# A change to a kernel

A Trainium2 kernel in raw Bass. Each change is traced through the code before it is run; then its result is given, and at the end why.

## The inputs

From the reference program:

~~~python
D_MODEL = 1024
BATCH = 1
SEQ = 1024
DEPTH = 2
GRID_W = 64
CTX_LEN = 256
NORM_EPS = 1e-6
ROPE_BASE = 10000.0
Q_BLOCK = 128
MLA_HEADS = 6
MLA_Q_RANK = 256
MLA_KV_RANK = 128
MLA_NOPE = 64
MLA_ROPE = 32
MLA_V = 64
MLA_WIDTH = MLA_HEADS * MLA_V
MLA_SCALE = (MLA_NOPE + MLA_ROPE) ** -0.5
SWA_HEADS = 6
SWA_KV_HEADS = 2
SWA_REP = SWA_HEADS // SWA_KV_HEADS
SWA_HEAD_DIM = 64
SWA_WINDOW = 128
SWA_WIDTH = SWA_HEADS * SWA_HEAD_DIM
SWA_SCALE = SWA_HEAD_DIM ** -0.5
CONV_CH = 256
CONV_K = 3
MIX_WIDTH = MLA_WIDTH + SWA_WIDTH + CONV_CH
IN_SPLITS = (MLA_Q_RANK, MLA_KV_RANK, MLA_ROPE, SWA_WIDTH, SWA_KV_HEADS * SWA_HEAD_DIM, SWA_KV_HEADS * SWA_HEAD_DIM, CONV_CH, CONV_CH, CONV_CH)
IN_WIDTH = sum(IN_SPLITS)
N_EXPERTS = 16
EXPERT_FF = 512
EC_CAPACITY_FACTOR = 2
N_MOD = 6
DEPTH_2 = 1
CHUNK = 64
PLE_DIM = 256
ROPE_THETA = 10000.0
GLA_HEADS = 4
GLA_WIDTH = D_MODEL // 2
GLA_DK = GLA_WIDTH // 2 // GLA_HEADS
GLA_DV = GLA_WIDTH // GLA_HEADS
GLA_GATE_RANK = 16
def setup_inputs(seed=0):
    out = dict(first_inputs(seed))
    for name, value in second_inputs(seed + 1).items():
        if name != "x":
            out[name + "_2"] = value
    return out
def setup_inputs(seed=0):
    import zlib
    import numpy as np
    out = dict(_drawn_inputs(seed))
    spreads = {}
    factors = {'norm1_g': 4.116,
     'mla_q_norm_g': 8.0,
     'mla_kv_norm_g': 8.0,
     'swa_sink': 8.0,
     'norm2_g': 4.761,
     'b_a_2': 2.957,
     'lam_q2_2': 8.0,
     'lam_k2_2': 8.0,
     'norm_ple_2': 3.056}
    for name, (base, spread) in spreads.items():
        noise = np.random.default_rng([zlib.crc32(name.encode()), seed]).standard_normal(out[name].shape)
        drawn = base * np.exp(spread * noise) if base else spread * noise
        out[name] = __import__('jax').numpy.asarray(drawn.astype(out[name].dtype))
    for name, factor in factors.items():
        out[name] = (out[name] * factor).astype(out[name].dtype)
    return out
~~~

## The kernel

This version passes the check below. Parts that the changes do not touch are left out, as marked.

~~~python
from contextlib import ExitStack, contextmanager
import math
import numpy as np
import concourse.bass as bass
from concourse import mybir
F32 = mybir.dt.float32
F32R = mybir.dt.float32r
BF16 = mybir.dt.bfloat16
U32 = mybir.dt.uint32
I32 = mybir.dt.int32
ALU = mybir.AluOpType
ACT = mybir.ActivationFunctionType
AX = mybir.AxisListType
P = 128
D = 1024
KD = D // P
NCTX, NLAT = 256, 1024
NT = NCTX + NLAT
TT = NT // P
CT = NCTX // P
EPS = 1e-6
LAYERS = 2
NE, FF = 16, 512
CAP_L, CAP_C = 2 * NLAT // NE, 2 * NCTX // NE
SLOTS = CAP_L + CAP_C
# ... lines 26 to 30 left out
NTS = NT + 4
XT0 = 0
HT0 = XT0 + KD * NTS
# ... lines 34 to 40 left out
def flat(ap):
    return ap.rearrange("p a n -> p (a n)")
class Links:
    def __init__(self, eng, sem):
        self.eng, self.sem, self.n, self.base = eng, sem, 0, 0
# ... lines 46 to 58 left out
        self.psum = ctx.enter_context(nc.psum_tensor("psum", [P, 8 * 512], F32))
        self.bank = [self.psum[:, 512 * b:512 * (b + 1)] for b in range(8)]
# ... lines 61 to 65 left out
        self.ident = const("ident", [P, P])
        self.ones = const("ones", [P, P])
# ... lines 68 to 79 left out
    def at(self, off, *shape, dt=F32):
        n = math.prod(shape)
        assert off + n <= ARENA, (off, shape)
        for r0, r1 in ((XT0, HT0), (HT0, PR0), (PR0, ARENA)):
            if dt == F32 and r0 <= off and off + n <= r1:
                start, size = r0, r1 - r0
                break
        else:
            head = off % 8
            start, size = off - head, head + n
        key = (start, size, dt)
        if dt != F32 or key not in self.tensors:
            name = f"words{start}_{len(self.tensors)}"
            self.tensors[key if dt == F32 else name] = t = self.nc.alloc_sbuf_tensor_at(
                name, [P, size], dt, offset=self.arena_at + 4 * start)
        else:
            t = self.tensors[key]
        v = t[:, off - start:off - start + n]
        if len(shape) == 2:
            v = v.rearrange("p (a b) -> p a b", a=shape[0])
        if len(shape) == 3:
            v = v.rearrange("p (a b c) -> p a b c", a=shape[0], b=shape[1])
        return v
# ... lines 103 to 107 left out
        mine, before = self.pools[self.turn % 2], self.pools[(self.turn + 1) % 2]
# ... lines 109 to 121 left out
def linear(k, M, KT, chunks, w_tile, rhs, evac, engines, wide=P, wring=FREE0, before=None, more=None):
    C = len(chunks)
# ... lines 124 to 185 left out
def pick(T, m, t0, n, rows=slice(0, P)):
# ... lines 187 to 195 left out
    def __init__(self, k, l, sem, ring, rows, banks, columns, groups, slots=4):
# ... lines 197 to 208 left out
        for kt in range(KD):
# ... lines 210 to 227 left out
        link = Links(dve, self.own)
# ... lines 229 to 231 left out
        at = l * 6 * KD
# ... lines 233 to 306 left out
            dve.tensor_scalar(k.negsink[:, :], k.vec[:, k.v["sink"]:k.v["sink"] + 6 * LAYERS], -1.0, None, ALU.mult)
# ... lines 308 to 312 left out
class Norm:
    def __init__(self, k, sem, src, dst, KT, chunks, gain, shift, at_, width=D, each=False, parts=None,
                 parked=None, banks=range(8)):
# ... lines 316 to 347 left out
        for c, (t0, n, kts) in enumerate(work):
# ... lines 349 to 354 left out
        for c, (t0, n, kts) in enumerate(self.work if self.parts else []):
# ... lines 356 to 364 left out
    def sums(self, pe, c):
        if c < len(self.work):
            k, (t0, n, kts) = self.k, self.work[c]
            for s, kt in enumerate(kts, self.upto[c]):
                pe.wait_ge(self.squared, s + 1)
                pe.matmul(k.bank[self.banks[c]][:, 0:n], k.ones[:, :], self.sq[:, s % 4, 0:n],
                          start=(kt == kts[0]), stop=(kt == kts[-1])).then_inc(self.summed, 1)
# ... lines 372 to 376 left out
        link = Links(dve, self.own)
        for c, (t0, n, kts) in enumerate(self.work):
# ... lines 379 to 405 left out
        t0, n = self.chunks[c]
# ... lines 407 to 412 left out
        for c, (t0, n) in enumerate(self.chunks):
# ... lines 414 to 416 left out
        for c, (t0, n) in enumerate(self.chunks):
# ... lines 418 to 421 left out
        for c, (t0, n) in enumerate(self.chunks):
# ... lines 423 to 432 left out
class Scaled:
    EARLY = 5
    def __init__(self, k, sem, src, chunks, gain, parts, ring, r, banks, first=None, width=D, slots=8, place=lambda c, kt: KD * c + kt + 1):
        self.RING, self.place = slots, place
# ... lines 437 to 440 left out
        self.hi_set, self.lo_set, self.squared, self.paired, self.summed, self.meaned, self.rooted, self.r_set, self.own = [sem() for _ in range(9)]
    def his(self, act, c, kts):
        t0, n = self.chunks[c]
        for kt in kts:
            act.activation(self.parts[0](kt, t0, n), self.src(kt, t0, n), ACT.Copy, scale=self.gain(kt, t0)).then_inc(self.hi_set, 1)
    def los(self, dve, c, kts):
        t0, n = self.chunks[c]
        for kt in kts:
            dve.wait_ge(self.hi_set, self.place(c, kt))
            dve.scalar_tensor_tensor(self.parts[1](kt, t0, n), self.src(kt, t0, n), self.gain(kt, t0),
                                     self.parts[0](kt, t0, n).bitcast(F32), ALU.mult, ALU.subtract).then_inc(self.lo_set, 1)
    def squares(self, act, c):
        t0, n = self.chunks[c]
# ... lines 454 to 461 left out
        for c, (t0, n) in enumerate(self.chunks):
# ... lines 463 to 466 left out
    def sums(self, pe, c):
        t0, n = self.chunks[c]
        if self.banks[c] in self.banks[:c] and not self.first:
            pe.wait_ge(self.meaned, self.banks.index(self.banks[c]) + 1)
        for w in range(self.sums_of):
            for p in range(KD // 2):
                s = KD // 2 * (self.sums_of * c + w) + p
                pe.wait_ge(self.paired, s + 1)
                pe.matmul(self.k.bank[self.banks[self.sums_of * c + w]][:, 0:n], self.k.ones[:, :],
                          self.sq[:, 2 * s % self.RING, 0:n], start=(p == 0), stop=(p == KD // 2 - 1)).then_inc(self.summed, 1)
    def means(self, dve, c):
        t0, n = self.chunks[c]
        dve.wait_ge(self.summed, KD // 2 * self.sums_of * (c + 1))
        bank = lambda w: self.k.bank[self.banks[self.sums_of * c + w]][:, 0:n]
        link = self.link(dve)
# ... lines 482 to 488 left out
    def link(self, dve):
        if self.linked is None:
            self.linked = Links(dve, self.own)
        return self.linked
    def roots(self, act, c):
        t0, n = self.chunks[c]
# ... lines 495 to 498 left out
    def inverses(self, dve, c):
        t0, n = self.chunks[c]
        for w in reversed(range(self.sums_of)):
            r = (self.r[w] if self.first else self.r)[:, t0:t0 + n]
            dve.wait_ge(self.rooted, self.sums_of * c + self.sums_of - w)
            dve.reciprocal(r, r).then_inc(self.r_set, 1)
    def wait_r(self, eng, c):
        eng.wait_ge(self.r_set, self.sums_of * (c + 1))
def scaled_linear(k, M, w_tile, scaled, wring, whi, evict, act_work=None, dve_work=None, sync_work=None, pe_work=None):
    raw, lo, hi = k.at(wring, 2, D), k.part(wring, 2, D), k.part(whi, 2, D)
    with k.stage() as (block, sem):
        loaded, full, free = sem(2), sem(4), sem(4)
        w_hi, w_lo, sent = sem(), sem(), sem()
        S = scaled(sem)
        C = len(S.chunks)
# ... lines 514 to 569 left out
        def _(dve):
            def split(n):
                dve.wait_ge(w_hi, n + 1)
                dve.tensor_tensor(lo[:, n % 2, :], raw[:, n % 2, :], hi[:, n % 2, :].bitcast(F32), ALU.subtract).then_inc(w_lo, 1)
# ... lines 574 to 598 left out
def split_linear(k, M, KT, chunks, w_tile, x, evac, engines, wring, make=None, before=None, beside=None, whi=None, wide=P):
    C, W = len(chunks), KT * wide
    raw, lo = k.at(wring, 2, W), k.part(wring, 2, W)
    hi = k.part(wring + 2 * W if whi is None else whi, 2, W)
    with k.stage() as (block, sem):
# ... lines 604 to 668 left out
        def _(dve):
            def split(n):
                dve.wait_ge(w_hi, n + 1)
                dve.tensor_tensor(lo[:, n % 2, :], raw[:, n % 2, :], hi[:, n % 2, :].bitcast(F32), ALU.subtract).then_inc(w_lo, 1)
# ... lines 673 to 677 left out
TAB0 = SV0 + 2 * NT
def prepare(k, l, with_ctx):
    PR = k.at(PR0, 15, NT)
    MIX = k.at(HT0, KD, NT)
    SV = k.at(SV0, NT // P * 2, P)
    cos, sin = k.at(TAB0, NLAT), k.at(TAB0 + NLAT, NLAT)
    mcos, msin = k.at(TAB0 + 2 * NLAT, NLAT), k.at(TAB0 + 3 * NLAT, NLAT)
    swap, tmp = k.at(TAB0 + 4 * NLAT, P), k.at(TAB0 + 4 * NLAT + P, 2, 512)
    tmpm = k.at(TAB0 + 4 * NLAT + P + 1024, NLAT)
# ... lines 687 to 689 left out
    with k.stage() as (block, sem):
# ... lines 691 to 696 left out
        def _(pe):
# ... lines 698 to 702 left out
            for g in range(3):
                pe.wait_ge(used, g + 1)
                for t in range(4 * g, min(4 * g + 4, NT // P)):
                    mm = pe.transpose(k.bank[g][:, (t % 4) * P:(t % 4) * P + P], PR[:, SVT, t * P:(t + 1) * P], k.ident[:, :])
                mm.then_inc(tfull, 1)
        @block.scalar
        def _(act):
            for g in range(3):
                act.wait_ge(tfull, g + 1)
                n = min(4, NT // P - 4 * g)
                act.activation(SV[:, 8 * g:8 * g + 2 * n, 0:64], k.bank[g][:, 0:n * P].rearrange("p (a b) -> p a b", b=64), ACT.Copy)
        @block.gpsimd
        def _(pool):
            pool.memset(SV[:, :, 64:P], 1.0)
# ... lines 717 to 719 left out
            for f in range(2):
                pool.wait_ge(y, f + 1)
                t0 = seq[0][0]
                pool.tensor_tensor(MIX[:, 6 + f, t0:NT], PR[:, CU + f, t0:NT], PR[:, CB + f, t0:NT], ALU.mult)
# ... lines 724 to 744 left out
                    link(dve.tensor_scalar(yy[:, t0:t0 + ln], zz[:, t0:t0 + ln], taps(1, f), None, ALU.mult))
                    link(dve.scalar_tensor_tensor(yy[:, t0 + 1:t0 + ln], zz[:, t0:t0 + ln - 1], taps(0, f),
                                                  yy[:, t0 + 1:t0 + ln], ALU.mult, ALU.add))
                    ins = dve.scalar_tensor_tensor(yy[:, t0:t0 + ln - 1], zz[:, t0 + 1:t0 + ln], taps(2, f),
                                                   yy[:, t0:t0 + ln - 1], ALU.mult, ALU.add)
                    if n == len(seq) - 1:
                        ins.then_inc(y, 1)
def window_attention(k, l, with_ctx):
# ... lines 753 to 771 stand in the diff
    tokens = lambda kind, b: (NCTX if kind else 0) + P * b
    band = lambda b: list(range(max(b - 1, 0), min(b + 2, NB)))
# ... lines 774 to 782 stand in the diff
        def _(pe):
            def scores(u):
                kind, b, h = units[u]
                g, f, n = h % 2, h // 2, u // H
                if h == 0:
                    if n == 0:
                        pe.wait_ge(blank, 2)
                    pe.wait_ge(k_lo, 2 * piece(u))
                    pe.wait_ge(q_lo, 2 * n + 2)
# ... lines 792 to 796 left out
                if kind:
# ... lines 798 to 802 left out
                for c0, k0, n_, ts in todo:
                    hide = [(c0 + P * x, masks[y]) for x, y in enumerate(ts) if y in masks]
                    pe.matmul(S[:, c0:c0 + n_], q2, keys[:, g, k0:k0 + n_], start=True, stop=False, skip_group_check=True)
                    mm = pe.matmul(S[:, c0:c0 + n_], q2, klo[:, g, k0:k0 + n_], start=False, stop=not hide, skip_group_check=True)
                    for c1, mask in hide:
                        mm = pe.matmul(S[:, c1:c1 + P], idb, mask, start=False, stop=True, skip_group_check=True)
                mm.then_inc(s_full, 1)
            def turned(u):
                pe.wait_ge(p_set, u + 1)
                if u:
                    pe.wait_ge(pt_a, u)
                    pe.wait_ge(pt_b, second(u)) if second(u) else None
                for t in range(tiles(u)):
                    mm = pe.transpose(k.bank[4 + t // 4][:, (t % 4) * P:(t % 4 + 1) * P], pr[:, u % 2, t * P:(t + 1) * P], k.ident[:, :])
                    if t == min(4, tiles(u)) - 1 or t == 4:
# ... lines 818 to 836 stand in the diff
                turned(u)
# ... lines 838 to 843 stand in the diff
        def _(pool):
            for g in range(2):
                pool.memset(klo[half(1 - g), g, :].bitcast(F32), 0.0).then_inc(blank, 1)
        @block.scalar
        def _(act):
            def keys_of(n):
                t0, nt = pieces[n]
                for g in range(2):
                    for r in (g, 1 - g):
                        ins = act.activation(keys[half(r), g, t0:t0 + nt], PR[half(g), SK, t0:t0 + nt], ACT.Copy)
                    ins.then_inc(k_hi, 1)
            def queries(n):
                if n >= 2:
                    act.wait_ge(s_full, H * (n - 1))
                t0 = tokens(*blocks[n])
# ... lines 859 to 874 stand in the diff
            if len(pieces) > 1:
# ... lines 876 to 890 stand in the diff
            def keys_of(n):
                t0, nt = pieces[n]
                for g in range(2):
                    dve.wait_ge(k_hi, 2 * n + g + 1)
                    dve.tensor_tensor(klo[half(g), g, t0:t0 + nt], PR[half(g), SK, t0:t0 + nt], keys[half(g), g, t0:t0 + nt].bitcast(F32),
                                      ALU.subtract).then_inc(k_lo, 1)
            def queries(n):
                t0 = tokens(*blocks[n])
                for g in range(2):
                    dve.wait_ge(q_hi, 2 * n + g + 1)
                    dve.tensor_tensor(qs[g][half(1 - g), n % 2, :, :], PR[half(g), SQ:SQ + 3, t0:t0 + P],
                                      qs[g][half(g), n % 2, :, :].bitcast(F32), ALU.subtract).then_inc(q_lo, 1)
            def maxima(u):
                h = units[u][2]
                dve.wait_ge(s_full, u + 1)
# ... lines 906 to 924 stand in the diff
                keys_of(1)
            maxima(1)
            for u in range(N):
                if tiles(u) > 4:
                    dve.wait_ge(t_full, count_t(u) + 2)
                    if u >= 2:
                        dve.wait_ge(pv_done, u - 1)
# ... lines 932 to 942 stand in the diff
    PR = k.at(PR0, 15, NT)
    QT, KT, V = k.at(XT0, 6, NT), k.at(KT0, 6, NT), k.at(V0, NT // P * 6, P)
    o = V0 + 6 * NT
    wk, wq, wv = k.at(o, 3, P), k.at(o + 384, 6, 2, P), k.at(o + 1920, 384)
    table, tmp = k.at(o + 2304, NLAT), k.at(o + 2304 + NLAT, 3, 512)
    latents = [(NCTX, 512), (NCTX + 512, 512)]
    items = [("k", t, t0, n) for t in range(3) for t0, n in [(0, NCTX)] + latents]
    items += [("q", h, t0, n) for h in range(6) for t0, n in ([(0, NCTX)] if with_ctx else []) + latents]
    items += [("v", t, t * P, P) for t in range(NT // P)]
    rotated = [x for x, (kind, _, t0, _) in enumerate(items) if kind == "q" and t0 >= NCTX]
    takes = lambda eng, x: {"k": True, "q": eng == "act" or x in rotated, "v": (items[x][1] % 2 == 0) == (eng == "act")}[items[x][0]]
    upto = lambda eng, x: sum(takes(eng, y) for y in range(x + 1))
    with k.stage() as (block, sem):
# ... lines 956 to 964 left out
        def _(pe):
            for x, (kind, m, t0, n) in enumerate(items):
                bank = k.bank[x % 8]
                if kind != items[x - 1][0] or x == 0:
                    pe.wait_ge({"k": k_in, "q": q_in, "v": v_in}[kind], 16)
# ... lines 970 to 972 left out
                if kind == "k":
                    pe.matmul(bank[:, 0:n], wk[:, m, :], PR[:, CKV, t0:t0 + n], start=True, stop=True).then_inc(full, 1)
                elif kind == "q":
# ... lines 976 to 982 left out
        def _(act):
            for x, (kind, m, t0, n) in enumerate(items):
# ... lines 985 to 988 left out
                if kind == "k":
                    ins = act.activation(KT[0:64, 2 * m, t0:t0 + n], bank[0:64, 0:n], ACT.Copy)
                elif kind == "q":
# ... lines 992 to 1000 left out
        def _(dve):
            for x, (kind, m, t0, n) in enumerate(items):
# ... lines 1003 to 1006 left out
                if kind == "k":
                    dve.tensor_copy(KT[0:64, 2 * m + 1, t0:t0 + n], bank[64:P, 0:n]).then_inc(out["dve"], 1)
                elif kind == "q":
# ... lines 1010 to 1019 left out
        def _(pool):
            pool.memset(V[:, :, 64:P], 1.0).then_inc(ones_set, 1)
            pool.wait_ge(ones_set, 1)
            for y, x in enumerate(rotated):
                kind, m, t0, n = items[x]
# ... lines 1025 to 1027 left out
def latent_attention(k, l, with_ctx):
    QT, KT, V, MIX = k.at(XT0, 6, NT), k.at(KT0, 6, NT), k.at(V0, NT // P * 6, P), k.at(HT0, KD, NT)
    H, R, LAG, ROW = 6, 4, 2, MLA_ROW
# ... lines 1031 to 1033 left out
    pt, rec = k.at(o, R, 512), k.at(o + R * 512, 512)
    pm, mx = k.at(o + (R + 1) * 512, 3, 4, 4), k.at(o + (R + 1) * 512 + 48, 3, 4)
    one = k.at(o + (R + 1) * 512 + 64, NT)
    units = []
# ... lines 1038 to 1040 left out
    N = len(units)
# ... lines 1042 to 1044 left out
        h, t0, n, keys = units[u]
# ... lines 1046 to 1062 left out
    with k.stage() as (block, sem):
        hi_set, lo_act, lo_set, one_set, a_full, a_max, m_set, m_full, m_row = [sem() for _ in range(9)]
        c_full, p_set, d_done, rec_set, o_out, own = [sem() for _ in range(6)]
        @block.tensor
        def _(pe):
            def rough(p):
                u, q, c0, n = pieces[p]
# ... lines 1070 to 1095 left out
            def values(x):
                u, t = steps[x]
                h, t0, n, keys = units[u]
                if t == 0 and u >= 2:
                    pe.wait_ge(o_out, 2 * (u - 1))
# ... lines 1101 to 1119 left out
        def _(act):
# ... lines 1121 to 1135 left out
            for x in range(len(steps)):
# ... lines 1137 to 1141 left out
                act.activation(pt[:, x % R, 0:n], k.bank[C_BANK[x % 2]][:, 0:n], ACT.Exp, scale=MLA_SCALE).then_inc(p_set, 1)
# ... lines 1143 to 1147 left out
        def _(pool):
            pool.memset(one[ROW:ROW + 1, :], 1.0).then_inc(one_set, 1)
            pool.wait_ge(one_set, 1)
            for h in range(1, H):
# ... lines 1152 to 1155 left out
                pool.tensor_tensor(k_lo[0:96, h % 2, :], KT[0:96, h, :], k_hi[0:96, h % 2, :].bitcast(F32), ALU.subtract).then_inc(lo_set, 1)
                pool.tensor_tensor(q_lo[0:96, h % 2, first:NT], QT[0:96, h, first:NT], q_hi[0:96, h % 2, first:NT].bitcast(F32),
                                   ALU.subtract).then_inc(lo_set, 1)
        @block.vector
        def _(dve):
            link = Links(dve, own)
            def maximum(p):
                u, q, c0, n = pieces[p]
# ... lines 1164 to 1166 left out
                dve.reduce_max(pm[:, u % 3, q, c0 // 512:c0 // 512 + 1], k.bank[S_BANK[p % 3]][:, 0:n], AX.X).then_inc(a_max, 1)
# ... lines 1168 to 1174 left out
            def outputs(u, half):
                h, t0, n, keys = units[u]
                c = slice(half * n // 2, (half + 1) * n // 2)
                bank = k.bank[O_BANK[u % 2]]
                dve.wait_ge(d_done, begin[u + 1])
                dve.reciprocal(rec[0:64, c], bank[64:P, c]).then_inc(rec_set, 1)
                dve.wait_ge(rec_set, 2 * u + half + 1)
                dve.tensor_tensor(MIX[64 * (h % 2):64 * (h % 2) + 64, h // 2, t0 + c.start:t0 + c.stop], bank[0:64, c], rec[0:64, c],
                                  ALU.mult).then_inc(o_out, 1)
            first = 0 if with_ctx else NCTX
            dve.wait_ge(hi_set, 1)
            dve.tensor_tensor(k_lo[0:96, 0, :], KT[0:96, 0, :], k_hi[0:96, 0, :].bitcast(F32), ALU.subtract).then_inc(lo_set, 1)
            dve.wait_ge(hi_set, 2)
            dve.tensor_tensor(q_lo[0:96, 0, first:NT], QT[0:96, 0, first:NT], q_hi[0:96, 0, first:NT].bitcast(F32),
                              ALU.subtract).then_inc(lo_set, 1)
# ... lines 1190 to 1203 left out
def mixed(k, l, with_ctx):
    XT, MIX = k.at(XT0, KD, NT), k.at(HT0, KD, NT)
# ... lines 1206 to 1210 left out
    residual(k, KD, KD, chunks, lambda m: tile_of(k.a["w_o"][l], m), parts, lambda m, t0: mod(k, l, 2, m, t0), parked,
             make=lambda sem: Parts(k, sem, MIX, KD, chunks, parts), beside=rest if l == 0 else None)
# ... lines 1213 to 1216 left out
def residual(k, M, KT, chunks, w_tile, rhs, gate, before=None, wring=FREE0, make=None, put=None, beside=None):
    XT = k.at(XT0, KD, NT)
# ... lines 1219 to 1238 left out
        t0 = chunks[0][0]
# ... lines 1240 to 1242 left out
def project_in(k, l, with_ctx):
    X, PR, MIX = k.at(XN0, KD, NT), k.at(PR0, 15, NT), k.at(HT0, KD, NT)
# ... lines 1245 to 1247 left out
    SV = k.at(SV0, NT // P * 2, P)
# ... lines 1249 to 1251 left out
    tmp, zeros, bias = k.at(o + NT + 4 * D, NLAT), k.at(SEL0 - D, D), k.at(o + NT + 4 * D + NLAT, 15, 2)
# ... lines 1253 to 1260 left out
    M = len(order)
# ... lines 1262 to 1264 left out
    tokens = [0 if with_ctx or n < 4 else NCTX for n in range(M)]
    first = 0 if with_ctx else NCTX
    q_parts = [(0, NCTX), (NCTX, 512), (NCTX + 512, 512)] if with_ctx else [(NCTX, 512), (NCTX + 512, 512)]
    at = {m: n for n, m in enumerate(order)}
# ... lines 1269 to 1272 left out
    with k.stage() as (block, sem):
# ... lines 1274 to 1279 left out
        S = Scaled(k, sem, lambda kt, t0, n: X[:, kt, t0:t0 + n], ALL, gain, parts, PR0, r, (6, 7, 6), slots=16,
                   place=lambda c, kt: 2 * kt + c + 1 if c < 2 else 2 * KD + kt + 1)
# ... lines 1282 to 1297 left out
        def _(pe):
            def sums(n):
                if n in (KV_SUMS, KV_SUMS + 1):
                    pe.wait_ge(kv_sq, 1)
                    if n == KV_SUMS:
                        for c in (1, 2):
                            t0, nt = ALL[c]
                            pe.matmul(k.bank[5 + c][:, 0:nt], k.ones[:, :], square[:, t0:t0 + nt], start=True, stop=True).then_inc(kv_sum, 1)
                    else:
                        pe.wait_ge(kv_mean, 2)
                        pe.matmul(k.bank[6][:, 0:NCTX], k.ones[:, :], square[:, 0:NCTX], start=True, stop=True).then_inc(kv_sum, 1)
                if n == TURN:
                    pe.wait_ge(ready, at[SVT] + 1)
                    for g in range(3):
                        if g == 0:
                            pe.wait_ge(kv_mean, 3)
                        if g == 2:
                            pe.wait_ge(own_sv, 1)
                        for t in range(4 * g, min(4 * g + 4, NT // P)):
                            mm = pe.transpose(k.bank[6 + g % 2][:, (t % 4) * P:(t % 4) * P + P], PR[:, SVT, t * P:(t + 1) * P], k.ident[:, :])
                        mm.then_inc(turned, 1)
                if n in (Q_SUMS, Q_SUMS + 1):
                    pe.wait_ge(q_sq, 2)
                    for c, (t0, nt) in enumerate(q_parts):
                        if (c < 2) != (n == Q_SUMS):
                            continue
                        if c < 2:
                            pe.wait_ge(own_sv, 3)
                        else:
                            pe.wait_ge(q_mean, 1)
                        for f, q in enumerate((square, square2)):
                            mm = pe.matmul(k.bank[6 + c % 2][:, 0:nt], k.ones[:, :], q[:, t0:t0 + nt], start=(f == 0), stop=(f == 1))
                        mm.then_inc(q_sum, 1)
# ... lines 1331 to 1545 left out
    with_ctx = l < LAYERS - 1
# ... lines 1547 to 1555 left out
def route(k, l, with_ctx):
    X, Y = k.at(XT0, KD, NT), k.at(HT0, KD, NT)
# ... lines 1558 to 1571 left out
    tiles = list(range(0 if with_ctx else CT, NT // P))
# ... lines 1573 to 1578 left out
    SUM, AFF, BACK, LISTS = 3, 2, 2, (4, 5, 3)
    ROW = (7, 0, 1)
    with k.stage() as (block, sem):
        ld, flip_in, sq_set, wp_set, shb_set, sh_full, sh_out, summed, part_set, folded = [sem() for _ in range(10)]
        meaned, rooted, r_set, y_set, row_full, row_out, added, fold_set = [sem() for _ in range(8)]
        sent = sem(3)
        sub, ex, aff, afft, top, back, own, late, turned = [sem() for _ in range(9)]
# ... lines 1586 to 1603 left out
        def _(pe):
# ... lines 1605 to 1626 left out
            def fold_part(c):
                which, t0, nt = chunks[c]
                pe.wait_ge(part_set, c + 1)
                for x in range(nt // P):
                    t = t0 // P + x
                    mm = pe.matmul(k.bank[SUM][:, 32 * t:32 * t + 32], parts[:, c, x * P:(x + 1) * P], fold, start=True, stop=True,
                                   skip_group_check=True)
                return mm
            def affinities():
                pe.wait_ge(aff, 1)
                for t in tiles:
                    rr = ctx_rows if t < CT else half_rows[(t - CT) // 4]
                    c0 = (t if t < CT else (t - CT) % 4) * P
# ... lines 1640 to 1697 left out
            mm.then_inc(back, 1)
        @block.scalar
        def _(act):
# ... lines 1701 to 1703 left out
            def store(m):
                act.wait_ge(added, m + 1)
                act.dma_start(rowsv[tiles[m]], rows[m % 3]).then_inc(sent[m % 3], 16)
            def row(m):
                if m == 0:
                    act.wait_ge(r_set, 1)
# ... lines 1710 to 1731 left out
            act.activation(sm[:, t_first:, :], sm[:, t_first:, :], ACT.Exp).then_inc(ex, 1)
# ... lines 1733 to 1755 left out
        def _(dve):
# ... lines 1757 to 1765 left out
            for w in range(len(sets)):
                dve.tensor_copy(shb[:, w], k.mods[:, shift0:shift0 + KD, w:w + 1].to_broadcast([P, KD, P])).then_inc(shb_set, 1)
            link(dve.tensor_tensor(fold, k.ident[:, 0:32], k.ident[:, 32:64], ALU.add))
            link(dve.tensor_tensor(fold, fold, k.ident[:, 64:96], ALU.add))
            dve.tensor_tensor(fold, fold, k.ident[:, 96:128], ALU.add).then_inc(fold_set, 1)
# ... lines 1771 to 1778 left out
            sums = k.bank[SUM][:, 32 * t_first:32 * NT // P].rearrange("p (t e) -> p t e", e=32)
            dve.tensor_scalar(r.rearrange("p (t a) -> p t a", a=1), sums[:, :, NE:NE + 1], 1.0 / D, EPS, ALU.mult, ALU.add).then_inc(meaned, 1)
            link(dve.tensor_copy(flat(cst), k.bank[SUM][:, 320:320 + 2 * NE]))
            dve.wait_ge(rooted, 1)
            dve.reciprocal(r, r).then_inc(r_set, 1)
            dve.wait_ge(r_set, 1)
# ... lines 1785 to 1789 left out
            dve.tensor_tensor(s, s, wide(st[:, 0, 0:n]), ALU.subtract).then_inc(sub, 1)
# ... lines 1791 to 1815 left out
            dve.wait_ge(back, 1)
# ... lines 1817 to 1826 left out
def experts(k, l, with_ctx):
    ring = k.at(HT0, 2, 12 * 1024)
    o = HT0 + 24 * 1024
    W = SLOTS if with_ctx else CAP_L
    side = (0, 1) if with_ctx else (1, 0)
    xg, xc = k.at(o, 2, D), k.at(o + 2 * D, 2, D)
# ... lines 1833 to 1841 left out
    groups = [(g, min(per, KD - g)) for g in range(0, KD, per)]
# ... lines 1843 to 1853 left out
    cslot = [slots[0:CAP_C, 2 + j:3 + j].bitcast(U32) for j in range(2)]
    lout, cout = slots[:, 4:5].bitcast(U32), slots[0:CAP_C, 5:6].bitcast(U32)
# ... lines 1856 to 1860 left out
    with k.stage() as (block, sem):
# ... lines 1862 to 1866 left out
        t_full, x_act, x_dve, gu_full, silu, hid_in, y_full, y_act, y_dve, yt_set = [sem() for _ in range(10)]
# ... lines 1868 to 1884 left out
        def _(pool):
# ... lines 1886 to 1891 left out
            def gather(e, j, steady):
                if steady:
                    pool.wait_ge(t_full, len(groups) * (e - 1))
# ... lines 1895 to 1899 left out
                if with_ctx:
                    hold(pool)
                    pool.tensor_copy(cslot[j], rc[0:CAP_C, sl(e)]).then_inc(idx_set, 1)
                    pool.wait_ge(idx_set, 2 * e + 2)
                    hold(pool)
                    pool.indirect_dma_start(xc[0:CAP_C, j, :], None, k.rows, bass.IndirectOffsetOnAxis(ap=cslot[j], axis=0)).then_inc(gc_in[j], 16)
            gather(0, 0, False)
            def body(i, first, last):
                for j in range(2):
# ... lines 1909 to 1920 left out
                    if with_ctx:
# ... lines 1922 to 1925 left out
                        pool.tensor_copy(cout, rc[0:CAP_C, sl(e)]).then_inc(out_idx, 1)
                        pool.wait_ge(out_idx, 2 * e + 2)
                        hold(pool)
                        pool.indirect_dma_start(acc, bass.IndirectOffsetOnAxis(ap=cout, axis=0), yc[0:CAP_C, j, :], None,
# ... lines 1930 to 1935 left out
        def _(pe):
            def transposes(e, i, j, steady):
                pe.wait_ge(g_in[j], 16 * i + 16)
                if with_ctx:
                    pe.wait_ge(gc_in[j], 16 * i + 16)
                for g, (k0, kn) in enumerate(groups):
                    if steady:
                        if g in GA:
                            pe.wait_ge(x_act, len(GA) * (e - 1) + GA.index(g) + 1)
                        else:
                            pe.wait_ge(x_dve, len(GV) * (e - 1) + GV.index(g) + 1)
# ... lines 1947 to 1955 stand in the diff
                for j in range(2):
                    e = 2 * i + j
                    pe.wait_ge(w_gu[j], 32 * i + 32)
                    pe.wait_ge(x_act, len(GA) * (e + 1))
                    pe.wait_ge(x_dve, len(GV) * (e + 1))
                    for m in range(4):
                        if not (first and j == 0 and m < 2):
                            pe.wait_ge(gated if thirds else hid_in, 4 * e + m - 1)
                        for u in range(2):
                            for kt in range(KD):
                                w0 = u * 4096 + kt * FF + m * P
                                mm = pe.matmul(k.bank[m % 2][:, u * W:(u + 1) * W], ring[:, side[j], w0:w0 + P],
                                               xgT[:, j, kt, 0:W], start=(kt == 0), stop=(kt == KD - 1))
# ... lines 1969 to 1975 left out
                    def down(bank, c0, c1, half):
                        for kt in range(4):
# ... lines 1978 to 1984 left out
                            mm = pe.matmul(k.bank[bank][0:c1 - c0, :], hid[:, j, kt, c0:c1], ring[:, side[j], w0:w0 + 512],
# ... lines 1986 to 1988 left out
                    if with_ctx:
                        if old:
                            pe.wait_ge(y_dve, 2 * e)
                        for kt in range(4):
                            for half in range(2):
                                w0, r0 = 8192 + kt * D + half * 512, 64 * half + 32 * (kt % 2)
                                mm = pe.matmul(k.bank[7][r0:r0 + CAP_C, :], hid[:, j, kt, CAP_L:SLOTS], ring[:, side[j], w0:w0 + 512],
                                               start=(kt < 2), stop=(kt >= 2), skip_group_check=True)
# ... lines 1997 to 2002 left out
        def take_x(eng, e, j, gs, done):
            for g in gs:
                k0, kn = groups[g]
                eng.wait_ge(t_full, len(groups) * e + g + 1)
                copy(eng, xgT[:, j, k0:k0 + kn, 0:W], k.bank[2 + g][:, 0:kn * W].rearrange("p (a b) -> p a b", b=W)).then_inc(done, 1)
        @block.scalar
        def _(act):
            def high_part(e, m):
                act.wait_ge(gated, 4 * e + m + 1)
                act.activation(hid_hi[:, m, 0:W], raw_hid[:, m % 2, 0:W], ACT.Copy).then_inc(h_hi, 1)
            take_x(act, 0, 0, GA, x_act)
            def body(i, first, last):
                for j in range(2):
                    e = 2 * i + j
                    for m in range(4):
# ... lines 2018 to 2020 left out
                        act.activation(sg[:, m % 2, 0:W], k.bank[m % 2][:, 0:W], ACT.Silu).then_inc(silu, 1)
# ... lines 2022 to 2043 left out
        def _(dve):
            def low_part(e, m):
                dve.wait_ge(h_hi, 4 * e + m + 1)
                dve.tensor_tensor(hid_lo[:, m, 0:W], raw_hid[:, m % 2, 0:W], hid_hi[:, m, 0:W].bitcast(F32), ALU.subtract).then_inc(hid_in, 1)
            take_x(dve, 0, 0, GV, x_dve)
            def body(i, first, last):
                for j in range(2):
                    e = 2 * i + j
                    for m in range(4):
# ... lines 2053 to 2063 left out
                        if m in (1, 2):
                            dve.wait_ge(d_hi, 2 * e + m)
                            w = pieces[m - 1]
                            dve.tensor_tensor(down_lo[:, side[j], w], ring[:, side[j], 8192:12288][:, w], down_hi[:, w].bitcast(F32), ALU.subtract).then_inc(d_lo, 1)
# ... lines 2068 to 2071 left out
                    if with_ctx:
# ... lines 2073 to 2075 left out
                        for h in range(2):
# ... lines 2077 to 2081 left out
                            dve.tensor_scalar(yc[0:CAP_C, j, cut], t, ac[0:CAP_C, sl(e)], None, ALU.mult).then_inc(y_dve, 1)
            pairs(dve, body)
def combine(k, l, with_ctx):
    XT = k.at(XT0, KD, NT)
    XM, XN = k.at(XM0, KD, NLAT), k.at(XN0, KD, NT)
    R = 8
    rows = k.at(PR0, R, D)
    tiles = list(range(0 if with_ctx else CT, TT))
    srcv = k.moe[l].rearrange("(t p) n -> t p n", p=P)
    with k.stage() as (block, sem):
# ... lines 2092 to 2099 left out
        def _(pe):
            for i in range(len(tiles)):
                pe.wait_ge(loaded[i % R], 16 * (i // R) + 16)
                for q in range(2):
# ... lines 2104 to 2106 left out
                    for f in range(4):
                        c0 = (4 * q + f) * P
# ... lines 2109 to 2123 left out
def second_half(k, l, gain):
    with_ctx = l < LAYERS - 1
    XT, HT = k.at(XT0, KD, NT), k.at(HT0, KD, NT)
# ... lines 2127 to 2132 left out
DH, DSCALE = 4, 64 ** -0.5
LAM_INIT = 0.8 - 0.6 * math.exp(0.0)
FFT = 22
GQ, GK, GA, GG, DQ, DK, GV, DV = 0, 2, 4, 5, 9, 13, 17, 21
NPROJ = 25
# ... lines 2138 to 2148 left out
def project2(k):
    X, PR = k.at(XM0, KD, NLAT), k.at(PR0, NPROJ, NLAT)
    col = lambda name, kt: k.vec[:, k.v[name] + kt:k.v[name] + kt + 1]
    both = k.gain[:, 0:KD, 0]
# ... lines 2153 to 2185 left out
        link = S.link(dve)
# ... lines 2187 to 2232 left out
        for kt in RES.get(n, ()):
            dve.scalar_tensor_tensor(X[:, kt, :], X[:, kt, :], col("final_g", kt), r1, ALU.mult, ALU.mult).then_inc(made["done"], 1)
    def act_work(act, n, free):
# ... lines 2236 to 2242 left out
        if n == DECAY:
            act.wait_ge(made["turned"], 8)
            for f in range(2):
                for c in range(2):
                    act.wait_ge(made["raw"], 2 * f + c + 1)
                    act.activation(db[f][:, 512 * c:512 * c + 512], k.bank[4 + 2 * f + c][:, :], ACT.Identity,
                                   bias=col("b_a", f)).then_inc(made["biased"], 1)
        if n == DECAY + 1:
            act.wait_ge(made["size"], 1)
            act.activation(eb, eb, ACT.Exp, scale=-1.0).then_inc(made["power"], 1)
# ... lines 2253 to 2279 left out
def linear_attention(k):
    PR, MIX = k.at(PR0, NPROJ, NLAT), k.at(HT0, KD, NT)
# ... lines 2282 to 2284 left out
    S, gate = k.at(PR0 + GV * NLAT, 2, NCH, P), PR[:, GG:GG + GH, :]
# ... lines 2286 to 2294 left out
    with k.stage() as (block, sem):
# ... lines 2296 to 2432 left out
        def _(dve):
# ... lines 2434 to 2466 left out
            def place(t):
                dve.wait_ge(turned, t + 1)
                if t == 0:
                    dve.wait_ge(grown, GH)
                tok = slice(t * P, (t + 1) * P)
                dve.tensor_tensor(MIX[:, 0:GH, NCTX + t * P:NCTX + (t + 1) * P], k.bank[t % 4].rearrange("p (a b) -> p a b", b=P),
                                  gate[:, :, tok], ALU.mult).then_inc(put, 1)
# ... lines 2474 to 2522 left out
def differential_attention(k):
    PR, MIX = k.at(PR0, NPROJ, NLAT), k.at(HT0, KD, NT)
# ... lines 2525 to 2531 left out
    units = [(h, i) for h in range(DH) for i in range(LT)]
    N = len(units)
    big = [i >= 4 for _, i in units]
    twos = lambda n: sum(big[:n])
    groups = lambda n: n + twos(n)
    base = lambda n, m: 1024 * m + (0 if big[n] else 512 * (n % 2))
    LATE = 3
    def sums(n, m):
        h, i = units[n]
        return st[:, n % 3, 1, 2:3] if m else s0[:, h, i:i + 1]
    carried = {LT * (h + 1) + LATE + q: (h, q) for h in range(DH - 1) for q in range(4)}
    with k.stage() as (block, sem):
        ld, vt, vt_a, s_full, nbs, ps, own, w2, tfull, t_a, t_d, of, oo = [sem() for _ in range(13)]
        ls, le, meaned, rooted, r_set, even, turned, put, sq = [sem() for _ in range(9)]
# ... lines 2546 to 2549 left out
        def _(pe):
# ... lines 2551 to 2594 left out
            def back(h, q, j):
                if q == 0:
                    pe.wait_ge(even, LT * (h + 1))
                if 4 * h + q > 1:
                    pe.wait_ge(put, 4 * h + q - 1)
                for x in range(2):
                    mm = pe.transpose(k.bank[6 + j][:, (2 + x) * P:(3 + x) * P], O[:, h % 2, 2 * q + x, :], k.ident[:, :])
                mm.then_inc(turned, 1)
# ... lines 2603 to 2626 left out
        def _(act):
            def exps(n, m):
                keys = (units[n][1] + 1) * P
                act.wait_ge(nbs, 2 * n + m + 1)
                if n >= 3:
                    act.wait_ge(tfull, groups(n - 2))
                act.activation(pr[:, n % 3, m, 0:keys], k.psum[:, base(n, m):base(n, m) + keys], ACT.Exp,
                               bias=st[:, n % 3, m, 1:2], scale=DSCALE, accum_out=sums(n, m)).then_inc(ps, 1)
            def weights(n):
# ... lines 2636 to 2638 left out
                kn = min(4, units[n][1] + 1)
# ... lines 2640 to 2683 left out
        def _(dve):
# ... lines 2685 to 2696 left out
            def rest(n):
                if big[n]:
# ... lines 2699 to 2701 left out
                    kn = units[n][1] + 1 - 4
# ... lines 2703 to 2714 left out
            def place(h, q, n):
                dve.wait_ge(turned, 4 * h + q + 1)
                dve.wait_ge(oo, n + 1)
                t0 = NCTX + 2 * q * P
                dve.tensor_scalar(MIX[:, 4 + h, t0:t0 + 2 * P], k.bank[6 + (LATE + q) % 2][:, 2 * P:4 * P], k.dgain[:, h:h + 1], None,
                                  ALU.mult).then_inc(put, 1)
# ... lines 2721 to 2756 left out
def feed_up(k):
    X, H = k.at(XF0, KD, NLAT), k.at(PR0, FFT, NLAT)
# ... lines 2759 to 2770 left out
        link = S.link(dve)
# ... lines 2772 to 2798 left out
def embed_and_finish(k):
    X = k.at(XT0, KD, NT)
# ... lines 2801 to 2808 left out
    with k.stage() as (block, sem):
        loaded, full = sem(2), sem(4)
        w_hi, w_lo, p_in, wp_in = [sem() for _ in range(4)]
        p_full, gated, sig, mixed_in, added, squared, gathered, t_full, t_mean, t_root, t_inv, scaled = [sem() for _ in range(12)]
        put = sem()
        out = sem(KD)
        S = Scaled(k, sem, lambda kt, t0, n: X[:, kt, NCTX + t0:NCTX + t0 + n], HALVES, lambda kt, t0: col("norm_ple", kt),
                   parts, ring, r, (6, 7))
# ... lines 2817 to 2974 left out
def feed_down(k, load_residual):
    XT, H = k.at(XT0, KD, NT), k.at(PR0, FFT, NLAT)
# ... lines 2977 to 2981 left out
    S = 2 * FFT
# ... lines 2983 to 3044 left out
def second_block(k):
    XT, HT, PR, MIX = k.at(XT0, KD, NT), k.at(HT0, KD, NT), k.at(PR0, NPROJ, NLAT), k.at(HT0, KD, NT)
# ... lines 3047 to 3059 left out
def layouts(i):
    f = lambda n: np.asarray(i[n])
    def tiles(w, cols, wide):
        K = w.shape[0]
        kp = min(K, P)
        w = w[:, cols] if cols is not None else w
        M = w.shape[1] // wide
        return np.ascontiguousarray(w.reshape(K // kp, kp, M, wide).transpose(2, 1, 0, 3).reshape(M, kp, -1))
# ... lines 3068 to 3085 left out
    kn = sum([span(h * 128, 64) for h in range(6)], [])
# ... lines 3087 to 3127 left out
    off, at = {}, 0
# ... lines 3129 to 3188 left out
~~~

## The check

Each version is built for the chip and then run in the instruction-level simulator with its race detector on. The run must end, and the outputs must be finite and agree with the reference within bounds. A version can fail by a data race, a semaphore race, a deadlock, NaN or inf, wrong values, a read of memory that it has not written, or a refusal by the build. The simulator fills memory that was never written with NaN and refuses most reads of bytes that still belong to an earlier tile.

## Change 1, to the kernel above

~~~diff
--- before.py
+++ after.py
@@ -753,19 +753,19 @@
     PR, MIX, SV = k.at(PR0, 15, NT), k.at(HT0, KD, NT), k.at(SV0, NT // P * 2, P)
     sink = k.negsink[:, 6 * l:6 * l + 6]
     prev, nxt, idb = (k.bmask[:, n * P:(n + 1) * P] for n in range(3))
-    NB, H = NLAT // P, 6
+    NB, H, WIDE = NLAT // P, 6, 72
     o = XT0
     keys, klo = k.part(o, 2, NT), k.part(o + 2 * NT, 2, NT)
     o += 4 * NT
     qs = [k.part(o + 6 * P * g, 2, 3, P) for g in range(2)]
     o += 12 * P
-    sinks, es = k.at(o, H, P), k.at(o + H * P, 2, P)
-    o += (H + 2) * P
+    heads = k.at(o, 2, H, 64)
+    o += 6 * P
     pr = k.at(o, 2, 5 * P)
     o += 10 * P
-    pt, rec = k.at(TAB0 + 1280, 2, 5, P), k.at(TAB0 + 1280 + 10 * P, 2, P)
-    mx, nb = k.at(o, 64), k.at(o + 64, 64)
-    assert o + 128 <= HT0
+    pt = k.at(TAB0 + 1280, 2, 5, P)
+    mx, nb, es = k.at(o, 64), k.at(o + 64, 64), k.at(o + 128, 2, 8)
+    assert o + 144 <= HT0
     blocks = ([(0, c) for c in range(CT)] if with_ctx else []) + [(1, b) for b in range(NB)]
     units = [(kind, b, h) for kind, b in blocks for h in range(H)]
     N = len(units)
@@ -774,9 +774,10 @@
     tiles = lambda u: CT + (len(band(units[u][1])) if units[u][0] else 0)
     second = lambda u: sum(tiles(n) > 4 for n in range(u))
     half = lambda g: slice(64 * g, 64 * g + 64)
+    sums = lambda n: k.bank[6 + n % 2][:, 0:H * WIDE].rearrange("p (h c) -> p h c", c=WIDE)
     with k.stage() as (block, sem):
         k_hi, k_lo, q_hi, q_lo, s_full, nb_set, p_set, sk_set, own = [sem() for _ in range(9)]
-        t_full, pt_a, pt_b, pv_done, r_set, o_out, blank = [sem() for _ in range(7)]
+        t_full, pt_a, pt_b, pv_done, args_set, o_out, blank, backed, placed = [sem() for _ in range(9)]
         pieces = ([(0, NCTX), (NCTX, NLAT)] if with_ctx else [(0, NT)])
         piece = lambda u: 2 if units[u][0] and with_ctx else 1
         @block.tensor
@@ -818,19 +819,25 @@
                         mm.then_inc(t_full, 1)
             def products(u):
                 kind, b, h = units[u]
-                if u >= 2:
-                    pe.wait_ge(o_out, u - 1)
-                pe.wait_ge(sk_set, u + 1)
-                out = k.bank[6 + u % 2][:, 0:P]
-                pe.matmul(out, es[:, u % 2, :], k.ident[:, :], start=True, stop=False)
+                n = u // H
+                if h == 0 and n >= 2:
+                    pe.wait_ge(o_out, n - 1)
                 for t in range(tiles(u)):
                     if t == 0:
                         pe.wait_ge(pt_a, u + 1)
                     if t == 4:
                         pe.wait_ge(pt_b, second(u + 1))
                     tile = t if t < CT else CT + band(b)[t - CT]
-                    mm = pe.matmul(out, SV[:, 2 * tile + h % 2, :], pt[:, u % 2, t, :], start=False, stop=(t == tiles(u) - 1))
+                    mm = pe.matmul(k.bank[6 + n % 2][:, h * WIDE:h * WIDE + 65], pt[:, u % 2, t, :], SV[:, 2 * tile + h % 2, 0:65],
+                                   start=(t == 0), stop=(t == tiles(u) - 1), skip_group_check=True)
                 mm.then_inc(pv_done, 1)
+            def back(n):
+                pe.wait_ge(o_out, n + 1)
+                if n:
+                    pe.wait_ge(placed, n)
+                for f in range(3):
+                    mm = pe.transpose(k.bank[5][:, (1 + f) * P:(2 + f) * P], flat(heads[:, n % 2, 2 * f:2 * f + 2, :]), k.ident[:, :])
+                mm.then_inc(backed, 1)
             scores(0)
             scores(1)
             for u in range(N):
@@ -838,6 +845,9 @@
                 if u + 2 < N:
                     scores(u + 2)
                 products(u)
+                if u > H and u % H == 2:
+                    back(u // H - 1)
+            back(N // H - 1)
         def count_t(u):
             return u + second(u)
         @block.gpsimd
@@ -859,16 +869,15 @@
                 for g in range(2):
                     act.activation(qs[g][half(g), n % 2, :, :], PR[half(g), SQ:SQ + 3, t0:t0 + P], ACT.Copy).then_inc(q_hi, 1)
             def exps(u):
-                h = units[u][2]
                 act.wait_ge(nb_set, u + 1)
                 if u >= 2:
                     act.wait_ge(t_full, count_t(u - 1))
                 n = tiles(u) * P
                 act.activation(pr[:, u % 2, 0:n], k.psum[:, 1024 * (u % 2):1024 * (u % 2) + n], ACT.Exp,
                                bias=nb[:, u:u + 1], scale=SWA_SCALE).then_inc(p_set, 1)
-                if u >= 2:
-                    act.wait_ge(pv_done, u - 1)
-                act.activation(es[:, u % 2, :], sinks[:, h, :], ACT.Exp, bias=nb[:, u:u + 1]).then_inc(sk_set, 1)
+            def sinks(n):
+                act.wait_ge(args_set, n + 1)
+                act.activation(es[:, n % 2, 0:H], es[:, n % 2, 0:H], ACT.Exp).then_inc(sk_set, 1)
             queries(0)
             keys_of(0)
             queries(1)
@@ -876,15 +885,17 @@
                 keys_of(1)
             exps(0)
             for u in range(N):
+                if u + 1 < N:
+                    exps(u + 1)
                 act.wait_ge(t_full, count_t(u) + 1)
                 if u >= 2:
                     act.wait_ge(pv_done, u - 1)
                 n = min(4, tiles(u))
                 act.activation(pt[:, u % 2, 0:n, :], k.bank[4][:, 0:n * P].rearrange("p (a b) -> p a b", b=P), ACT.Copy).then_inc(pt_a, 1)
-                if u + 1 < N:
-                    exps(u + 1)
                 if u % H == 2 and 2 <= u // H + 1 < len(blocks):
                     queries(u // H + 1)
+                if u % H == H - 1:
+                    sinks(u // H)
         @block.vector
         def _(dve):
             link = Links(dve, own)
@@ -906,19 +917,25 @@
                 n = tiles(u) * P
                 link(dve.reduce_max(mx[:, u:u + 1], k.psum[:, 1024 * (u % 2):1024 * (u % 2) + n], AX.X))
                 dve.tensor_scalar(nb[:, u:u + 1], mx[:, u:u + 1], -SWA_SCALE, sink[:, h:h + 1], ALU.mult, ALU.min).then_inc(nb_set, 1)
-            def outputs(u):
-                kind, b, h = units[u]
-                t0 = tokens(kind, b)
-                out = k.bank[6 + u % 2]
-                dve.wait_ge(pv_done, u + 1)
-                dve.reciprocal(rec[0:64, u % 2, :], out[64:P, 0:P]).then_inc(r_set, 1)
-                dve.wait_ge(r_set, u + 1)
-                dve.tensor_tensor(MIX[half(h % 2), 3 + h // 2, t0:t0 + P], out[0:64, 0:P], rec[0:64, u % 2, :], ALU.mult).then_inc(o_out, 1)
+            def arguments(n):
+                dve.wait_ge(nb_set, H * (n + 1))
+                dve.tensor_tensor(es[:, n % 2, 0:H], nb[:, H * n:H * (n + 1)], sink, ALU.subtract).then_inc(args_set, 1)
+            def outputs(n):
+                e = es[:, n % 2, 0:H]
+                per_head = e.rearrange("p (h a) -> p h a", a=1)
+                dve.wait_ge(sk_set, n + 1)
+                dve.wait_ge(pv_done, H * (n + 1))
+                if n >= 2:
+                    dve.wait_ge(backed, n - 1)
+                link(dve.tensor_tensor(per_head, sums(n)[:, :, 64:65], per_head, ALU.add))
+                link(dve.reciprocal(e, e))
+                dve.tensor_tensor(heads[:, n % 2], sums(n)[:, :, 0:64], per_head.to_broadcast([P, H, 64]), ALU.mult).then_inc(o_out, 1)
+            def place(n):
+                t0 = tokens(*blocks[n])
+                dve.wait_ge(backed, n + 1)
+                dve.tensor_copy(MIX[:, 3:6, t0:t0 + P], k.bank[5][:, P:4 * P].rearrange("p (f c) -> p f c", c=P)).then_inc(placed, 1)
             queries(0)
             keys_of(0)
-            link(dve.memset(sinks[:, :, 0:64], -1e30))
-            for h in range(H):
-                link(dve.tensor_scalar(sinks[:, h, 64:P], k.ones[:, 0:64], sink[:, h:h + 1], -1.0, ALU.mult, ALU.mult))
             maxima(0)
             queries(1)
             if len(pieces) > 1:
@@ -932,11 +949,17 @@
                     dve.tensor_copy(pt[:, u % 2, 4, :], k.bank[5][:, 0:P]).then_inc(pt_b, 1)
                 if u + 2 < N:
                     maxima(u + 2)
-                if u:
-                    outputs(u - 1)
+                    if (u + 2) % H == H - 1:
+                        arguments((u + 2) // H)
+                if u > H:
+                    if u % H == 1:
+                        outputs(u // H - 1)
+                    if u % H == 4:
+                        place(u // H - 1)
                 if u % H == 2 and 2 <= u // H + 1 < len(blocks):
                     queries(u // H + 1)
-            outputs(N - 1)
+            outputs(N // H - 1)
+            place(N // H - 1)
 KT0, V0 = PR0 + 6 * NT, PR0 + 12 * NT
 MLA_ROW = 96
 def latent_projections(k, l, with_ctx):
@@ -1947,9 +1970,13 @@
                     for kt in range(k0, k0 + kn):
                         c0 = (kt - k0) * W
                         mm = pe.transpose(k.bank[2 + g][:, c0:c0 + P], xg[:, j, kt * P:(kt + 1) * P], k.ident[:, :])
-                        if with_ctx:
-                            mm = pe.transpose(k.bank[2 + g][:, c0 + P:c0 + W], xc[0:CAP_C, j, kt * P:(kt + 1) * P],
-                                              k.ident[0:CAP_C, 0:CAP_C])
+                    if not with_ctx:
+                        mm.then_inc(t_full, 1)
+                for g, (k0, kn) in enumerate(groups if with_ctx else []):
+                    for kt in range(k0, k0 + kn):
+                        c0 = (kt - k0) * W
+                        mm = pe.transpose(k.bank[2 + g][:, c0 + P:c0 + W], xc[0:CAP_C, j, kt * P:(kt + 1) * P],
+                                          k.ident[0:CAP_C, 0:CAP_C])
                     mm.then_inc(t_full, 1)
             transposes(0, 0, 0, False)
             def body(i, first, last):
~~~

### Trace

1. Hunks in diff order.
 - Setup: `WIDE` is 72; `heads` [2,6,64] replaces `sinks`; `es` shrinks to [2,8]; `rec` goes.
 - Stage: `sums(n)` views columns 0:432 of bank `6 + n % 2`; `r_set` goes; `args_set`, `backed` and `placed` arrive.
 - PE: `products` swaps its operands and packs six heads per bank; `back(n)` transposes `heads` into bank 5, columns 128:512.
 - PE loop: `back` at u = 8, 14, ..., and once after the loop.
 - ACT: `exps(u + 1)` moves ahead of the `pt_a` copy; `sinks(n)` runs once per block.
 - DVE: `arguments`, `outputs` and `place` run per block; the old sink setup goes.
 - DVE loop: `outputs` at u%6=1, `place` at u%6=4, and both after the loop.
 - Experts: the context transposes move to a second loop over groups.

2. Is there space, and are the views legal? `heads` takes 768 words, exactly 6P; the old pair took 8P. The tail grows from 128 to 144, so the total shrinks by 240 words. `nb` needs one column per unit: ten blocks of six give 60, below 64. Head 5 ends at 5*72+65 = 425, inside 512. Space and bounds hold.

3. Is the new product right? `pt[:, u % 2, t, :]` is [keys, queries] and is now stationary; the moving operand is `SV[..., 0:65]`, whose column 64 holds the 1.0 of `pool.memset(SV[:, :, 64:P], 1.0)`. Each query partition gets 64 values and its row sum. `start=(t == 0)` for head 1 clears the bank's written bits, which matters only to an open group. Head 0's last matmul was issued earlier, and the PSUM page says clearing leaves data alone. Heads run one after another, so no partial sum is lost.

4. Is the sink term the same? Formerly it was exp(-sink_slice + nb), with `sink` the negated vector. Now `arguments` forms `nb - sink` and ACT exponentiates it. `nb` has one value per query partition and head, so the [P,6] layout matches column 64. The reciprocal and the broadcast multiply each use at most one PSUM input. Dependent steps go through `link`, and the value agrees.

5. Who orders `es`? `arguments(0)` runs at DVE u=3, after `maxima(5)`, waiting `nb_set` 6. `sinks(0)` waits `args_set` 1; `outputs(0)` waits `sk_set` 1. Slot 0 is rewritten by `arguments(2)` at u=15, after `outputs(0)` at u=7 on the same queue, with later linked operations between. The last call is at u=57, n=9. No reader precedes its writer.

6. Does the early `exps` deadlock? ACT at u needs `nb_set` u+2 from `maxima(u+1)`, on DVE at iteration u-1, which needs `scores(u+1)`, on PE at iteration u-1. It also needs `t_full` at `count_t(u)`, i.e. `turned(u-1)`. None of these waits for `pt_a` of u. For u=0, `maxima(1)` precedes the loop. The chain moves forward.

7. Do the block waits move? `outputs(0)` at DVE u=7 needs `pv_done` 6 and `sk_set` 1; PE reaches `products(5)` without it. `back(0)` at PE u=8 needs `o_out` 1. `place(0)` at DVE u=10 needs `backed` 1. `back(1)` at PE u=14 needs `placed` 1. `products(12)` needs `o_out` 1 before reusing bank 6. `outputs(2)` at u=19 needs `backed` 1 before rewriting `heads` slot 0. At the end `outputs(9)`, `back(9)` and `place(9)` follow, with `placed` 9 from u=58. All counts are met.

8. Does `back` collide with the DVE's copy from bank 5? That copy, `k.bank[5][:, 0:P]`, belongs to the fifth tile. `back` at u=20 follows `products(20)`, whose t=4 branch waits `pt_b` at `second(21)`, covering unit 20's copy. The PE's next write is later in its own order. This direction closes.

9. Does `place` collide with the PE's next fifth-tile transpose? Take with_ctx, block 3 (latent b=1, five tiles), units 18 to 23. At u=22 the DVE does the `pt_b` copy of unit 22, `maxima(24)`, then `place(2)`, which reads `k.bank[5][:, P:4 * P]`. The PE's next item is `turned(23)`, whose t=4 transpose writes `k.bank[4 + t // 4]`, bank 5, columns 0:128. What must `turned(23)` await?
 - `p_set` 24 is `exps(23)`, which needs `maxima(23)`, run at DVE u=21: before `place(2)`.
 - `pt_a` 23 is ACT's copy for unit 22, which does not depend on `place`.
 - `pt_b` at `second(23)` counts through unit 22's copy, which the DVE issues before `place(2)`.
 - `placed` is awaited only in `back(n)`, next at PE u=26.
 Before it, the DVE work that `scores(24)` and `products(22)` are shown to wait for is all earlier: `k_lo` from before the loop, `q_lo` from u=20, `pt_b` from the copy just named. Lines 792 to 796 of `scores` are left out and could hold a wait; `place` itself increments only `placed`.

10. Is there an edge the other way? `place(2)` waits only `backed` 3, set at PE u=20. The DVE's earlier waits in that iteration are on `t_full` for unit 22, `pv_done` 21 and, in `maxima(24)`, `s_full` 25. Nothing makes it follow `turned(23)`. The DVE first does `maxima(24)` over five tiles and then a 384-column read, while the PE has only short products before `turned(23)`, so overlap is plausible as well as unordered.

11. Do disjoint columns save it? Both accesses cover all 128 partitions of bank 5. The Trainium skill's PSUM page says a TensorE write and a VectorE access in one bank and quadrant collide even at disjoint columns, and must be guarded by bank. So this is a bank conflict. It recurs for every five-tile block: blocks 3 to 8 in the first layer. Unit `u+2` is safe where it has a fifth tile, because its `pt_b` count follows `place` on the DVE queue.

12. Banks 6 and 7? `outputs(n-1)` reads one bank while `products` for block n fills the other; reuse waits for `o_out`. No conflict there.

13. Experts: both `g_in` and `gc_in` are awaited before any transpose, and the steady `x_act`/`x_dve` waits cover each bank in the first loop. With context, `t_full` rises once per group in the second loop, in order, after both writes; without it, in the first. Those steady waits name the previous expert, so the later increment forms no cycle.

14. Weighing: layout, values, space and wait counts hold. The remaining fault is `place` reading bank 5 with nothing ordering it against `turned(u + 1)`. The forecast is a data race in the form of a PSUM bank conflict, first possible at unit 23. The doubt is whether the detector judges by bank or only by bytes, since the columns are disjoint.

Verdict before the run: it fails with a data race (chance of passing: 24 in 100).

### Result

The version failed with a data race.

~~~text
PsumBankConflict: PSUM bank conflict (core 0): PE WRITE(psum) and the earlier DVE READ(psum) both use PSUM bank 5, partitions 0-31, and nothing orders them: the earlier instruction is DVE instruction #247 and engine PE is only synchronized with DVE instructions through #246.
Prior Instruction I-3865 : DVE TensorCopy wait:S[stage0_16]>=2 out=[dt.float32@words10272_1_51_set+3968:[[10272, 128], [1280, 3], [1, 128]]] in=[dt.float32@psum_set+2688:[[4096, 128], [1, 384]]]  update:S[stage0_17]++1
Current Instruction I-2316 :  PE Matmult out=[dt.float32@psum_set+2560:[[4096, 128], [1, 128]]] in=[dt.float32@ident_set:[[128, 128], [1, 128]], dt.float32@words0_11_2047_set+7936:[[10272, 128], [1, 128]]] start_tensor_calc=True stop_tensor_calc=True is_transpose=True tile_size=(128, 128) tile_position=(0, 0)  update:S[stage0_9]++1
~~~

## Trying a fix

Step 9 found it, one pair late. Offset 3968, `backed` 2: `place(1)`, u=16, reading 2688. PE's 2560 write from `pr` slot 0 is `turned(18)`: unit 17 lacks a fifth tile, refuting step 11's safe `u+2`. Every fifth-tile transpose must await all places of earlier DVE iterations.

~~~diff
--- before.py
+++ after.py
@@ -815,4 +815,6 @@
                     pe.wait_ge(pt_b, second(u)) if second(u) else None
                 for t in range(tiles(u)):
+                    if t == 4 and u + 1 >= 2 * H:
+                        pe.wait_ge(placed, (u + 1) // H - 1)
                     mm = pe.transpose(k.bank[4 + t // 4][:, (t % 4) * P:(t % 4 + 1) * P], pr[:, u % 2, t * P:(t + 1) * P], k.ident[:, :])
                     if t == min(4, tiles(u)) - 1 or t == 4:
~~~

`place(n)` runs at DVE u=6n+10, so a fifth-tile write from unit 6n+11 on awaits `placed` n+1: 2 for unit 18, 3 for unit 23. That `place` needs `backed` from PE u=6n+8, and the preceding `maxima(6n+12)` needs scores issued at PE u=6n+10, so no cycle forms. No space or semaphore is added. The remaining risk is a second conflict, or wrong values, that this stop hid. Chance of passing: 86 in 100.

The patched version passed the check.

The run confirms the cure: the fifth tiles of units 18 and 23, and of the last unit of each later five-tile block, now wait for `placed`, whatever the columns; the patched version was not run on a chip. The added wait is needed at most at the first fifth tile after each `place`, since `pt_b` orders later ones. It gives up the overlap of that transpose with `place`.

## Why change 1 failed

The rule, from the PSUM page and the message, is that accesses by two engines to one bank and quadrant must be ordered, even on disjoint columns. Before the change bank 5 held only the fifth tile, guarded by `pt_b`. On a chip an overlap raises `PSUM_COLLISION` and can spoil the read, by the PSUM page; no chip was run.

The trace in hindsight. Steps 9 and 10 decided it, with step 11's rule on banks: no PE wait ahead of the next fifth-tile transpose covers `place`.

Step 11, "Unit `u+2` is safe where it has a fifth tile", is false for u=16: `second(18)` is 0, so the wait for `pt_b` holds nothing back. It does hold for u=22. Its blocks 3 to 8 therefore omit the `place` that runs in block 2.

Step 14, "first possible at unit 23", is false: in the layer with context it is unit 18.

Step 9's pair, `place(2)` with `turned(23)`, is unordered by the printed waits, with lines 792 to 796 unseen; the patched version orders it too.

The result settles step 14's doubt: for accesses by two engines to PSUM, the checker judges by bank and partitions, not by bytes.

To carry over. When a change puts a second use into unused columns of a PSUM bank, check every access to that bank against every access by another engine in the same quadrant, reads and writes alike, including the first time a counting wait holds nothing back because its count is still zero.
